# A change to a kernel

A Trainium2 kernel in Tile for eight cores. Each change is traced through the code before it is run; then its result is given, and at the end why.

## The inputs

From the reference program:

~~~python
D_MODEL = 2048
BATCH = 1
SEQ = 256
DEPTH = 2
HEAD_DIM = 64
SGU_WIDTH = D_MODEL // 2
N_SGU_HEADS = SGU_WIDTH // HEAD_DIM
SGU_HEAD_DIM = SGU_WIDTH // N_SGU_HEADS
CHUNK = 128
ATTN_WIDTH = D_MODEL - SGU_WIDTH
N_Q_HEADS = ATTN_WIDTH // HEAD_DIM
N_KV_HEADS = 4
GROUP = N_Q_HEADS // N_KV_HEADS
WINDOW = 128
BLOCK = 128
NUM_BUCKETS = 32
MAX_DISTANCE = 128
IN_WIDTH = 2 * SGU_WIDTH + N_Q_HEADS * HEAD_DIM + 2 * N_KV_HEADS * HEAD_DIM
D_FF = -(-8 * D_MODEL // (3 * 256)) * 256
EPS = 1e-6
NEG_INF = -1e30
kernel_name = "hybrid_sgu_swa_sink_trunk"
_drawn_inputs = setup_float32
def setup_float32(seed: int = 0) -> dict:
    key = jax.random.key(0)
    ks = jax.random.split(key, 20)
    f32 = jnp.float32
    nrm = lambda k, shape, sc: jax.random.normal(k, shape, f32) * sc
    gain = lambda k, shape: 1.0 + 0.02 * jax.random.normal(k, shape, f32)
    return {
        "x": jax.random.normal(ks[0], (BATCH, SEQ, D_MODEL), f32),
        "rel_bias": nrm(ks[1], (NUM_BUCKETS, N_Q_HEADS), 0.1),
        "norm1_g": gain(ks[2], (DEPTH, D_MODEL)),
        "w_in": nrm(ks[3], (DEPTH, D_MODEL, IN_WIDTH), D_MODEL ** -0.5),
        "sgu_norm_g": gain(ks[4], (DEPTH, N_SGU_HEADS, SGU_HEAD_DIM)),
        "sgu_w": nrm(ks[5], (DEPTH, N_SGU_HEADS, CHUNK, CHUNK), CHUNK ** -0.5),
        "sgu_b": gain(ks[6], (DEPTH, N_SGU_HEADS, CHUNK)),
        "q_norm_g": gain(ks[7], (DEPTH, HEAD_DIM)),
        "k_norm_g": gain(ks[8], (DEPTH, HEAD_DIM)),
        "sinks": nrm(ks[9], (DEPTH, N_Q_HEADS), 0.5),
        "out_norm_a": gain(ks[10], (DEPTH, SGU_WIDTH)),
        "out_norm_b": gain(ks[11], (DEPTH, ATTN_WIDTH)),
        "w_out": nrm(ks[12], (DEPTH, D_MODEL, D_MODEL), D_MODEL ** -0.5),
        "norm2_g": gain(ks[13], (DEPTH, D_MODEL)),
        "w_gate": nrm(ks[14], (DEPTH, D_MODEL, D_FF), D_MODEL ** -0.5),
        "w_up": nrm(ks[15], (DEPTH, D_MODEL, D_FF), D_MODEL ** -0.5),
        "w_down": nrm(ks[16], (DEPTH, D_FF, D_MODEL), D_FF ** -0.5),
    }
def setup_float32(seed=0):
    import zlib
    import numpy as np
    out = dict(_drawn_inputs(seed))
    spreads = {}
    factors = {'sgu_norm_g': 7.437,
     'sgu_b': 4.959,
     'q_norm_g': 4.72,
     'k_norm_g': 4.646,
     'out_norm_a': 3.962,
     'out_norm_b': 3.755,
     'norm2_g': 3.852,
     'sinks': 5.55}
    for name, (base, spread) in spreads.items():
        noise = np.random.default_rng([zlib.crc32(name.encode()), seed]).standard_normal(out[name].shape)
        drawn = base * np.exp(spread * noise) if base else spread * noise
        out[name] = __import__('jax').numpy.asarray(drawn.astype(out[name].dtype))
    for name, factor in factors.items():
        out[name] = (out[name] * factor).astype(out[name].dtype)
    return out
def setup_inputs():
    return {k: jnp.asarray(v).astype(jnp.bfloat16) for k, v in setup_float32(0).items()}
~~~

## The kernel

This version passes the check below. Lines that stand in the diff are not repeated here, as marked.

~~~python
import math
import ml_dtypes
import numpy as np
import concourse.bass as bass
from concourse import mybir
BF = mybir.dt.bfloat16
F32 = mybir.dt.float32
F16 = mybir.dt.float16
I32 = mybir.dt.int32
ACT = mybir.ActivationFunctionType
ALU = mybir.AluOpType
AX = mybir.AxisListType
NCORE = 8
D = 2048
KC = 16
DEPTH = 2
FF = 704
FG = ((0, 384), (384, 320))
EPS = 1e-6
NEG = -1e30
GRP = [list(range(8))]
def input_shard_spec():
    ax = ("core_a", "core_b", "hbm")
    return {
        "rel_bias": (None, ax),
        "sgu_norm_g": (None, ax, None),
        "sgu_w": (None, ax, None, None),
        "sgu_b": (None, ax, None),
        "sinks": (None, ax),
        "out_norm_a": (None, ax),
        "out_norm_b": (None, ax),
        "w_out": (None, None, ax),
        "norm2_g": (None, ax),
        "w_gate": (None, None, ax),
        "w_up": (None, None, ax),
        "w_down": (None, ax, None),
    }
def _bucket(n):
    n = np.maximum(n, 0)
    nf = np.maximum(n, 1).astype(np.float32)
    large = 16 + (np.log(nf / np.float32(16)) / np.float32(math.log(8.0)) * np.float32(16)).astype(np.int32)
    return np.where(n < 16, n, np.minimum(large, 31))
def _onehot():
    oh = np.zeros((33, 384), np.float32)
    oh[32, :] = NEG
    for i in range(128, 256):
        oh[32, i] = 0.0
        oh[int(_bucket(np.array([255 - i]))[0]), i] = 1.0
    return oh.astype(ml_dtypes.bfloat16)
def kernel(tc, ins, outs):
    nc = tc.nc
    x_in, out = ins["x"], outs[0]
    bf = ml_dtypes.bfloat16
    c_ident = nc.inline_tensor(np.eye(128, dtype=np.float32).astype(bf), name="c_ident")
    c_anti = nc.inline_tensor(np.eye(128, dtype=np.float32)[::-1].copy().astype(bf), name="c_anti")
    c_mask = nc.inline_tensor(np.triu(np.ones((128, 128), np.float32)).astype(bf), name="c_mask")
    c_oh = nc.inline_tensor(_onehot(), name="c_oh")
    scr = nc.dram_tensor("rb_scr", [2, 384], BF)
    pid = nc.sync.partition_id()
    gpid = nc.gpsimd.partition_id()
    import contextlib
    with contextlib.ExitStack() as st:
        const = st.enter_context(tc.sbuf_pool(name="const", bufs=1))
        wp = st.enter_context(tc.sbuf_pool(name="wp", bufs=1))
        sb = st.enter_context(tc.sbuf_pool(name="sb", bufs=1))
        pz = st.enter_context(tc.psum_pool(name="pz", bufs=1))
        psc = st.enter_context(tc.psum_pool(name="psc", bufs=1))
        ptp = st.enter_context(tc.psum_pool(name="ptp", bufs=2))
        pde = st.enter_context(tc.psum_pool(name="pde", bufs=4))
        xin = []
        for b in range(2):
            xt = const.tile([128, D], BF, name=f"xin{b}")
            xin.append(xt)
        xres = [const.tile([128, 256], F32, name=f"xres{b}") for b in range(2)]
        xown = [const.tile([128, 256], BF, name=f"xown{b}") for b in range(2)]
        win = [wp.tile([128, KC, 512], BF, name=f"win{l}") for l in range(1)] * 2
        wo = [wp.tile([128, KC, 256], BF, name=f"wo{l}") for l in range(1)] * 2
        wg1 = wp.tile([128, KC, 320], BF, name="wg_1")
        wu1 = wp.tile([128, KC, 320], BF, name="wu_1")
        wg = [[wp.tile([128, KC, 384], BF, name=f"wg{l}_0"), wg1] for l in range(2)]
# ... lines 81 to 100 stand in the diff
                for q in range(4):
# ... lines 102 to 120 stand in the diff
        identh = const.tile([128, 128], F16, name="identh")
        nc.gpsimd.tensor_copy(identh[:], ident[:])
        rows = const.tile([34, 128], BF, name="rows")
        nc.scalar.dma_start(out=rows[0:16, :], in_=ins["norm1_g"][0].rearrange("(c p) -> c p", p=128))
        nc.gpsimd.dma_start(
            out=rows[16:18, :], in_=ins["norm1_g"][1, bass.ds(gpid * 256, 256)].rearrange("(c p) -> c p", p=128)
        )
        nc.gpsimd.dma_start(out=rows[18:22, :], in_=ins["norm2_g"][:, :].rearrange("l (c p) -> (l c) p", p=128))
        nc.gpsimd.dma_start(out=rows[22:24, :], in_=ins["out_norm_a"][:, :])
        nc.gpsimd.dma_start(out=rows[24:26, :], in_=ins["out_norm_b"][:, :])
        for h in range(2):
            nc.gpsimd.dma_start(out=rows[26:28, 64 * h : 64 * h + 64], in_=ins["q_norm_g"][:, :])
            nc.gpsimd.dma_start(out=rows[28:30, 64 * h : 64 * h + 64], in_=ins["k_norm_g"][:, :])
        nc.gpsimd.dma_start(out=rows[30:34, :], in_=ins["sgu_b"][:, :, :].rearrange("l h t -> (l h) t"))
        anti = const.tile([128, 128], BF, name="anti")
        nc.gpsimd.dma_start(out=anti[:], in_=c_anti[:, :])
        mask = const.tile([128, 128], BF, name="mask")
        nc.gpsimd.dma_start(out=mask[:], in_=c_mask[:, :])
        oh = const.tile([33, 384], BF, name="oh")
        nc.scalar.dma_start(out=oh[:], in_=c_oh[:, :])
        relb = const.tile([33, 2], BF, name="relb")
        nc.vector.memset(relb[:], 1.0)
        nc.scalar.dma_start(out=relb[0:32, :], in_=ins["rel_bias"][:, :])
        sw = const.tile([128, 4, 128], BF, name="sw")
        nc.gpsimd.dma_start(out=sw[:], in_=ins["sgu_w"][:, :, :, :].rearrange("l h t s -> t (l h) s"))
        gs = const.tile([128, 4, 64], BF, name="gs")
        nc.gpsimd.dma_start(
            out=gs[:].rearrange("p a d -> p (a d)"),
            in_=ins["sgu_norm_g"][:, :, :].rearrange("l h d -> (l h d)").unsqueeze(0).to_broadcast([128, 256]),
        )
        snk = const.tile([128, 4], BF, name="snk")
        nc.gpsimd.dma_start(
            out=snk[:], in_=ins["sinks"][:, :].rearrange("l h -> (l h)").unsqueeze(0).to_broadcast([128, 4])
        )
        G = const.tile([128, 34], F32, name="G")
        pg = ptp.tile([128, 34], BF, name="pg", tag="tp")
        nc.tensor.transpose(pg[:], rows[:], ident[0:34, 0:34])
        nc.vector.tensor_copy(G[:], pg[:])
        SQD = math.sqrt(float(D))
        nc.vector.tensor_scalar(out=G[:, 0:22], in0=G[:, 0:22], scalar1=SQD, scalar2=None, op0=ALU.mult)
        nc.vector.tensor_scalar(out=G[:, 22:26], in0=G[:, 22:26], scalar1=32.0, scalar2=None, op0=ALU.mult)
        nc.vector.tensor_scalar(out=G[:, 28:30], in0=G[:, 28:30], scalar1=8.0, scalar2=None, op0=ALU.mult)
        gs8 = const.tile([128, 4, 64], F32, name="gs8")
        nc.gpsimd.tensor_scalar(out=gs8[:], in0=gs[:], scalar1=8.0, scalar2=None, op0=ALU.mult)
        nsnk = const.tile([128, 4], F32, name="nsnk")
        nc.vector.tensor_scalar(out=nsnk[:], in0=snk[:], scalar1=-1.0, scalar2=None, op0=ALU.mult)
        prb = ptp.tile([2, 384], F32, name="prb", tag="tp")
        nc.tensor.matmul(prb[:], lhsT=relb[:], rhs=oh[:], start=True, stop=True)
        rbs = const.tile([2, 384], BF, name="rbs")
        nc.vector.tensor_copy(rbs[:], prb[:])
        nc.scalar.dma_start(out=scr[:, :], in_=rbs[:])
        T = const.tile([128, 2, 256], BF, name="T")
        nc.scalar.dma_start(out=T[:], in_=bass.AP(scr, 0, [[1, 128], [384, 2], [1, 256]]))
        wT = const.tile([128, 4, 128], BF, name="wT")
        for i in range(4):
            pw = ptp.tile([128, 128], BF, name="pw", tag="tp")
            nc.tensor.transpose(pw[:], sw[:, i, :], ident[:])
            nc.vector.tensor_tensor(out=wT[:, i, :], in0=pw[:], in1=mask[:], op=ALU.mult)
        qTz = [const.tile([128, 2, 128], F16, name=f"qTz{b}") for b in range(2)]
        hbuf = [const.tile([128, 768], BF, name=f"h{b}") for b in range(2)]
        for b in range(2):
            nc.gpsimd.memset(qTz[b][:], 0.0)
            nc.gpsimd.memset(hbuf[b][:, 704:768], 0.0)
        mixs = [const.tile([128, 260], BF, name=f"mixs{b}") for b in range(2)]
        xs = [const.tile([128, 258], F16, name=f"xs{b}") for b in range(2)]
        part = xin
        rA = [const.tile([128, NCORE, 260], BF, name=f"rA{b}") for b in range(2)]
        rD = [const.tile([128, NCORE, 256], BF, name=f"rD{b}") for b in range(2)]
        rX = [const.tile([128, NCORE, 258], F16, name=f"rX{b}") for b in range(2)]
        fin = [const.tile([128, 256], BF, name=f"fin{b}") for b in range(2)]
        xT0 = [const.tile([128, KC, 128], F16, name=f"xT0_{b}") for b in range(2)]
        rF = [t[:].bitcast(BF).rearrange("p c t -> p (c t)").rearrange("p (r f) -> p r f", r=NCORE) for t in xT0]
        kT = [const.tile([128, 256], F16, name=f"kT{l}") for l in range(2)]
# ... lines 194 to 200 stand in the diff
            nc.vector.tensor_scalar(
                out=y[:].bitcast(I32), in0=xh[:].bitcast(I32), scalar1=-0.5, scalar2=float(0x5EF759DF), op0=ALU.mult, op1=ALU.add
            )
            for it in range(2):
                if w == 1:
                    nc.vector.scalar_tensor_tensor(out=t[:], in0=y[:], scalar=y[:], in1=xh[:], op0=ALU.mult, op1=ALU.mult)
                else:
                    nc.vector.tensor_tensor(out=t[:], in0=y[:], in1=y[:], op=ALU.mult)
                    nc.vector.tensor_tensor(out=t[:], in0=t[:], in1=xh[:], op=ALU.mult)
                nc.vector.scalar_tensor_tensor(
                    out=y[:] if it == 0 else dst, in0=t[:], scalar=-1.5, in1=y[:], op0=ALU.add, op1=ALU.mult
                )
        scl = [const.tile([128, 1], F32, name=f"scl{b}") for b in range(2)]
        eps = [const.tile([128, 1], F32, name=f"eps{b}") for b in range(2)]
        def set_eps(b):
            nc.vector.tensor_scalar(
                out=eps[b][:], in0=scl[b][:], scalar1=scl[b][:], scalar2=float(D * EPS), op0=ALU.mult, op1=ALU.mult
            )
        def xstat(b, recv):
            ss = sb.tile([128, 1], F32, name=f"ss{b}", bufs=2)
            v = recv[b][:, :, 256:258].bitcast(F32).rearrange("p r o -> p o r")
            nc.vector.tensor_reduce(out=ss[:], in_=v, axis=AX.X, op=ALU.add)
            r = sb.tile([128, 1], F32, name=f"r{b}", bufs=2)
            rstd(r[:], ss[:], D, eps=eps[b][:])
            nc.vector.tensor_tensor(out=scl[b][:], in0=scl[b][:], in1=r[:], op=ALU.mult)
            set_eps(b)
# ... lines 227 to 236 stand in the diff
                if b == 0:
                    nc.vector.tensor_scalar(out=xn[b][:, cs], in0=xin[b][:, cs], scalar1=scl[b][:], scalar2=None, op0=ALU.mult)
                else:
                    nc.scalar.activation(xn[b][:, cs], xin[b][:, cs], ACT.Copy, scale=scl[b][:])
                for i in range(4):
                    c = 4 * q + i
                    nc.tensor.transpose(px[:, i, :], xn[b][:, 128 * c : 128 * c + 128], identh[:])
                nc.vector.tensor_tensor(
                    out=xT0[b][:, 4 * q : 4 * q + 4, :],
                    in0=px[:],
# ... lines 247 to 285 stand in the diff
                scalar1=r3[:, 2:3],
# ... lines 287 to 300 stand in the diff
            nc.tensor.matmul(scv, lhsT=anti[:], rhs=T[:, :, 256 - nk : 256], start=True, stop=False, skip_group_check=True)
            for h in range(2):
                nc.tensor.matmul(
                    sc[:, h, 0:nk], lhsT=qTz[b][:, h, :], rhs=kT[l][:, 0:nk], start=False, stop=(h == 1), skip_group_check=True
                )
            nm = sb.tile([128, 2], F32, name="nm", bufs=2)
            nc.vector.tensor_reduce(out=nm[:], in_=scv, axis=AX.X, op=ALU.max, negate=True)
            nm2 = sb.tile([128, 2], F32, name="nm2", bufs=2)
            nc.vector.tensor_tensor(out=nm2[:], in0=nm[:], in1=nsnk[:, 2 * l : 2 * l + 2], op=ALU.min)
            P = sb.tile([128, 2, 256], BF, name="P", bufs=2)
            den = sb.tile([128, 2], F32, name="den", bufs=2)
            for h in range(2):
                nc.scalar.activation(
                    P[:, h, 0:nk], sc[:, h, 0:nk], ACT.Exp, bias=nm2[:, h : h + 1], accum_out=den[:, h : h + 1]
                )
# ... lines 316 to 355 stand in the diff
                    nc.tensor.matmul(
                        pv[:, h, :], lhsT=PT[:, h, j, :], rhs=vb[l][j][:], start=(j == 0), stop=(j == b)
                    )
            ob = sb.tile([128, 2, 64], BF, name="ob", bufs=2)
# ... lines 360 to 372 stand in the diff
            tx = ptp.tile([128, 2, 128], F16, name="tx", tag="tp")
            for j in range(2):
                nc.tensor.transpose(tx[:, j, :], xb[:, 128 * j : 128 * j + 128], identh[:])
            nc.vector.tensor_tensor(
                out=xs[b][:, 0:256].rearrange("p (j t) -> p j t", j=2),
                in0=tx[:],
# ... lines 379 to 386 stand in the diff
                out=ss[:], in_=rA[b][:, :, 256:260].bitcast(F32).rearrange("p r s -> p s r"), axis=AX.X, op=ALU.add
# ... lines 388 to 393 stand in the diff
                    nc.tensor.matmul(
                        y[:, 256 * half : 256 * half + 256],
                        lhsT=rA[b][:, c, 128 * half : 128 * half + 128],
                        rhs=wo[l][:, 8 * half + c, :],
# ... lines 398 to 403 stand in the diff
            )
            nc.vector.scalar_tensor_tensor(
                out=xres[b][:], in0=y[:, 256:512], scalar=rab[:, 1:2], in1=t1[:], op0=ALU.mult, op1=ALU.add
# ... lines 407 to 453 stand in the diff
            nc.vector.tensor_tensor(out=a4[:], in0=d[:, 0:4, :], in1=d[:, 4:8, :], op=ALU.add)
            a2 = sb.tile([128, 2, 256], F32, name="a2", bufs=1)
            nc.vector.tensor_tensor(out=a2[:], in0=a4[:, 0:2, :], in1=a4[:, 2:4, :], op=ALU.add)
            a1 = sb.tile([128, 256], F32, name="a1", bufs=1)
            nc.vector.tensor_tensor(out=a1[:], in0=a2[:, 0, :], in1=a2[:, 1, :], op=ALU.add)
            if l + 1 < DEPTH:
# ... lines 460 to 491 stand in the diff
~~~

## The check

Each version is built for the chip and then run in the instruction-level simulator with its race detector on. The run must end, and the outputs must be finite and agree with the reference within bounds. A version can fail by a data race, a semaphore race, a deadlock, NaN or inf, wrong values, a read of memory that it has not written, or a refusal by the build. The simulator fills memory that was never written with NaN and refuses most reads of bytes that still belong to an earlier tile. Tile gives a tile its slot at its first write; tiles of one tag take their slots in the order in which the code first writes them, while other ready work may be reordered; a deadlock over slots is found when the kernel is built.

## Change 1, to the kernel above

~~~diff
--- before.py
+++ after.py
@@ -81,20 +81,36 @@
         wu = [[wp.tile([128, KC, 384], BF, name=f"wu{l}_0"), wu1] for l in range(2)]
         wd = [wp.tile([128, 6, D], BF, name="wd")] * 2
         kvo = (pid // 2) * 64
-        def load_win(l):
-            wi = ins["w_in"][l].rearrange("(c p) n -> p c n", p=128)
-            for q in range(4):
-                cs = slice(4 * q, 4 * q + 4)
-                for i, (off, n) in enumerate(
-                    ((pid * 128, 128), (pid * 128 + 1024, 128), (pid * 128 + 2048, 128), (kvo + 3072, 64), (kvo + 3328, 64))
-                ):
-                    dst = (0, 128, 256, 384, 448)[i]
-                    nc.sync.dma_start(out=win[l][:, cs, dst : dst + n], in_=wi[:, cs, bass.ds(off, n)])
-        def load_wo(l):
+        loads = []
+        def wdma(out, in_, depth=3):
+            d = nc.sync.dma_start(out=out, in_=in_)
+            if depth and len(loads) >= depth:
+                tc.add_manual_dep(
+                    d.ins, loads[-depth].ins.name,
+                    mybir.DependencyInfo(mybir.DependencyClass.Sync, mybir.DependencyReason.DATA),
+                    reason="bounded prefetch",
+                )
+            loads.append(d)
+        def load_win(l, qs=range(4), depth=3):
+            uvq = ins["w_in"][l, :, 0:3072].rearrange("(c p) (i n) -> p c i n", p=128, i=3)
+            kv = ins["w_in"][l, :, 3072:3584].rearrange("(c p) (i n) -> p c i n", p=128, i=2)
+            for q in qs:
+                for c0 in range(4 * q, 4 * q + 4, 2):
+                    cs = slice(c0, c0 + 2)
+                    for c in range(c0, c0 + 2):
+                        wdma(
+                            win[l][:, c, 0:384].rearrange("p (i n) -> p i n", i=3),
+                            uvq[:, c, :, bass.ds(pid * 128, 128)],
+                            depth,
+                        )
+                        wdma(
+                            win[l][:, c, 384:512].rearrange("p (i n) -> p i n", i=2), kv[:, c, :, bass.ds(kvo, 64)], depth
+                        )
+        def load_wo(l, depth=3):
             w = ins["w_out"][l].rearrange("(c p) n -> p c n", p=128)
             for q in range(4):
                 cs = slice(4 * q, 4 * q + 4)
-                nc.sync.dma_start(out=wo[l][:, cs, :], in_=w[:, cs, :])
+                wdma(wo[l][:, cs, :], w[:, cs, :], depth)
         def load_gu(l, groups=(0, 1)):
             for g in groups:
                 o, n = FG[g]
@@ -102,19 +118,24 @@
                     cs = slice(4 * q, 4 * q + 4)
                     for w, t in (("w_gate", wg), ("w_up", wu)):
                         src = ins[w][l].rearrange("(c p) n -> p c n", p=128)
-                        nc.sync.dma_start(out=t[l][g][:, cs, :], in_=src[:, cs, o : o + n])
+                        wdma(t[l][g][:, cs, :], src[:, cs, o : o + n])
         def load_wd(l):
             if l == 0:
                 nc.gpsimd.memset(wd[l][64:128, 5, :], 0.0)
             for k in range(6):
                 n = 128 if k < 5 else 64
-                nc.sync.dma_start(out=wd[l][0:n, k, :], in_=ins["w_down"][l][128 * k : 128 * k + n, :])
-        for b in range(2):
-            nc.sync.dma_start(out=xin[b][:], in_=x_in[0, 128 * b : 128 * b + 128, :])
-        load_win(0)
+                for hf in range(2):
+                    wdma(
+                        wd[l][0:n, k, 1024 * hf : 1024 * hf + 1024],
+                        ins["w_down"][l][128 * k : 128 * k + n, 1024 * hf : 1024 * hf + 1024],
+                    )
+        nc.sync.dma_start(out=xin[0][:], in_=x_in[0, 0:128, :])
+        load_win(0, (0,), 0)
+        nc.sync.dma_start(out=xin[1][:], in_=x_in[0, 128:256, :])
+        load_win(0, (1, 2, 3), 0)
         for b in range(2):
             nc.sync.dma_start(out=xown[b][:], in_=x_in[0, 128 * b : 128 * b + 128, bass.ds(pid * 256, 256)])
-        load_wo(0)
+        load_wo(0, 0)
         load_gu(0)
         ident = const.tile([128, 128], BF, name="ident")
         nc.scalar.dma_start(out=ident[:], in_=c_ident[:, :])
@@ -194,7 +215,7 @@
         vb = [[const.tile([128, 64], BF, name=f"vb{l}{b}") for b in range(2)] for l in range(2)]
         def rstd(dst, src, n, eps=None):
             w = src.shape[1]
-            xh = sb.tile([128, w], F32, name="nxh", bufs=4)
+            xh = sb.tile([128, w], F32, name="nxh", bufs=6)
             y = sb.tile([128, w], F32, name="ny", bufs=4)
             t = sb.tile([128, w], F32, name="nt", bufs=4)
             nc.vector.tensor_scalar(out=xh[:], in0=src, scalar1=float(n * EPS) if eps is None else eps, scalar2=0.5, op0=ALU.add, op1=ALU.mult)
@@ -227,10 +248,17 @@
             return r
         st0 = [const.tile([128, 1], F32, name=f"st0_{b}") for b in range(2)]
         xn = [wd[0][:, b, :].bitcast(F16) for b in range(2)]
-        for b in range(2):
-            nc.scalar.activation(rD[b][:].rearrange("p r f -> p (r f)"), xin[b][:], ACT.Square, accum_out=st0[b][:])
+        hT = [const.tile([128, 6, 128], BF, name=f"hT{b}") for b in range(2)]
+        COL = 1 / 1.95
+        def start(b):
+            if b == 0:
+                nc.scalar.activation(rD[b][:].rearrange("p r f -> p (r f)"), xin[b][:], ACT.Square, accum_out=st0[b][:])
+            else:
+                nc.vector.scalar_tensor_tensor(
+                    out=rD[b][:].rearrange("p r f -> p (r f)"), in0=xin[b][:], scalar=1.0, in1=xin[b][:],
+                    op0=ALU.mult, op1=ALU.mult, accum_out=st0[b][:],
+                )
             rstd(scl[b][:], st0[b][:], D)
-            set_eps(b)
             for q in range(4):
                 px = ptp.tile([128, 4, 128], F16, name="px", tag="tp")
                 cs = slice(512 * q, 512 * q + 512)
@@ -247,39 +275,58 @@
                     in1=G[:, 4 * q : 4 * q + 4].unsqueeze(2).to_broadcast([128, 4, 128]),
                     op=ALU.mult,
                 )
+                yield 400, 0
+            set_eps(b)
             nc.gpsimd.tensor_copy(xres[b][:], xown[b][:])
-        load_wd(0)
         def lhs_x(b, l, c):
             if l == 0:
                 return xT0[b][:, c, :]
             return rX[b][:, c // 2, (c % 2) * 128 : (c % 2) * 128 + 128]
+        WIN_AT = [9000, 12000, 15000, 18000]
+        EXCH = 2200
         def stage_a(l, b):
+            if l == 0 and b == 0:
+                yield "at", WIN_AT[0]
+            if l == 0 and b == 1:
+                load_wd(0)
+            if l:
+                yield "acq", "z"
+            z = (pde if l == 0 else pz).tile([128, 512], F32, name="z", tag="de" if l == 0 else "z")
+            for q in range(4):
+                if l == 0:
+                    yield "at", WIN_AT[q]
+                for c in range(4 * q, 4 * q + 4):
+                    nc.tensor.matmul(z[:], lhsT=lhs_x(b, l, c), rhs=win[l][:, c, :], start=(c == 0), stop=(c == KC - 1))
+                if q < 3:
+                    yield 4 * 512 * COL, 0
+            if b == 1 and l + 1 < DEPTH:
+                load_win(l + 1)
+            yield 4 * 512 * COL, 100
+            yield "rel", "z"
+            return z
+        def stage_b(cc, sem, l, b, z):
+            mx = mixs[b]
+            stats = mx[:, 256:260].bitcast(F32)
             r = xstat(b, rX)[:] if l else 1.0
-            z = pz.tile([128, 512], F32, name="z", tag="z")
-            for c in range(KC):
-                nc.tensor.matmul(z[:], lhsT=lhs_x(b, l, c), rhs=win[l][:, c, :], start=(c == 0), stop=(c == KC - 1))
             uv = sb.tile([128, 256], BF, name=f"uv{b}")
             kv = sb.tile([128, 192], F32, name=f"kv{b}")
             nc.vector.tensor_scalar(out=kv[:], in0=z[:, 256:448], scalar1=r, scalar2=None, op0=ALU.mult)
-            nc.vector.tensor_scalar(out=vb[l][b][:], in0=z[:, 448:512], scalar1=r, scalar2=None, op0=ALU.mult)
-            nc.scalar.activation(uv[:], z[:, 0:256], ACT.Gelu, scale=r)
-            return uv, kv
-        def stage_b(cc, sem, l, b, uv, kv):
-            mx = mixs[b]
-            stats = mx[:, 256:260].bitcast(F32)
+            nc.scalar.activation(uv[:, 128:256], z[:, 128:256], ACT.Gelu, scale=r)
             sq = sb.tile([128, 192], F32, name="sq", bufs=2)
             nc.vector.tensor_tensor(out=sq[:], in0=kv[:, 0:192], in1=kv[:, 0:192], op=ALU.mult)
             s3 = sb.tile([128, 3], F32, name="s3", bufs=2)
             nc.vector.tensor_reduce(out=s3[:], in_=sq[:].rearrange("p (h d) -> p h d", d=64), axis=AX.X, op=ALU.add)
+            s2 = sb.tile([128, 2], F32, name="s2", bufs=2)
+            j0 = sb.tile([128, 128], BF, name="j0", bufs=2)
+            for h in range(2):
+                nc.scalar.activation(
+                    j0[:, 64 * h : 64 * h + 64], uv[:, 128 + 64 * h : 192 + 64 * h], ACT.Square, accum_out=s2[:, h : h + 1]
+                )
+            nc.scalar.activation(uv[:, 0:128], z[:, 0:128], ACT.Gelu, scale=r)
+            nc.scalar.activation(vb[l][b][:], z[:, 448:512], ACT.Copy, scale=r)
             r3 = sb.tile([128, 3], F32, name="r3", bufs=2)
             rstd(r3[:], s3[:], 64)
             qn = sb.tile([128, 4, 64], F16, name="qn", bufs=2)
-            nc.vector.tensor_tensor(
-                out=qn[:, 0:2, :],
-                in0=kv[:, 0:128].rearrange("p (h d) -> p h d", d=64),
-                in1=r3[:, 0:2].unsqueeze(2).to_broadcast([128, 2, 64]),
-                op=ALU.mult,
-            )
             nc.vector.tensor_scalar(
                 out=qn[:, 2:4, :],
                 in0=kv[:, 128:192].unsqueeze(1).to_broadcast([128, 2, 64]),
@@ -287,14 +334,31 @@
                 scalar2=None,
                 op0=ALU.mult,
             )
+            nc.vector.tensor_tensor(
+                out=qn[:, 0:2, :],
+                in0=kv[:, 0:128].rearrange("p (h d) -> p h d", d=64),
+                in1=r3[:, 0:2].unsqueeze(2).to_broadcast([128, 2, 64]),
+                op=ALU.mult,
+            )
+            yield 0, 2000
             tq = ptp.tile([128, 256], F16, name="tq", tag="tp")
+            nc.tensor.transpose(tq[:, 128:256], qn[:, 2:4, :].rearrange("p h d -> p (h d)"), identh[:])
             nc.tensor.transpose(tq[:, 0:128], qn[:, 0:2, :].rearrange("p h d -> p (h d)"), identh[:])
-            nc.tensor.transpose(tq[:, 128:256], qn[:, 2:4, :].rearrange("p h d -> p (h d)"), identh[:])
             nc.vector.tensor_scalar(
                 out=kT[l][:, 128 * b : 128 * b + 128], in0=tq[:, 128:256], scalar1=G[:, 28 + l : 29 + l], scalar2=None, op0=ALU.mult
             )
-            nc.scalar.activation(qTz[b][0:64, 0, :], tq[0:64, 0:128], ACT.Copy, scale=G[0:64, 26 + l : 27 + l])
-            nc.scalar.activation(qTz[b][64:128, 1, :], tq[64:128, 0:128], ACT.Copy, scale=G[64:128, 26 + l : 27 + l])
+            for h in range(2):
+                ps = slice(64 * h, 64 * h + 64)
+                nc.scalar.activation(qTz[b][ps, h, :], tq[ps, 0:128], ACT.Copy, scale=G[ps, 26 + l : 27 + l])
+            rv = sb.tile([128, 2], F32, name="rv", bufs=2)
+            rstd(rv[:], s2[:], 64)
+            vn = sb.tile([128, 2, 64], BF, name="vn", bufs=2)
+            for h in range(2):
+                nc.vector.scalar_tensor_tensor(
+                    out=vn[:, h, :], in0=uv[:, 128 + 64 * h : 192 + 64 * h], scalar=rv[:, h : h + 1],
+                    in1=gs8[:, 2 * l + h, :], op0=ALU.mult, op1=ALU.mult,
+                )
+            yield 256 * COL, 500
             nk = 128 * (b + 1)
             sc = psc.tile([128, 2, 256], F32, name="sc", tag="sc")
             scv = sc[:, :, 0:nk]
@@ -316,40 +380,32 @@
             es = sb.tile([128, 2], F32, name="es", bufs=2)
             nc.vector.tensor_tensor(out=es[:], in0=nm2[:], in1=nsnk[:, 2 * l : 2 * l + 2], op=ALU.subtract)
             nc.scalar.activation(es[:], es[:], ACT.Exp)
-            rd = sb.tile([128, 2], F32, name="rd", bufs=2)
-            nc.vector.tensor_tensor(out=rd[:], in0=den[:], in1=es[:], op=ALU.add)
-            nc.vector.reciprocal(rd[:], rd[:])
+            yield 2 * nk * COL, 300
+            pg2 = ptp.tile([128, 128], F32, name="pgate", tag="tp")
+            for h in range(2):
+                nc.tensor.matmul(pg2[:, 64 * h : 64 * h + 64], lhsT=wT[:, 2 * l + h, :], rhs=vn[:, h, :], start=True, stop=True)
+            oa = sb.tile([128, 2, 64], BF, name="oa", bufs=2)
+            for h in range(2):
+                nc.vector.scalar_tensor_tensor(
+                    out=oa[:, h, :], in0=pg2[:, 64 * h : 64 * h + 64], scalar=G[:, 30 + 2 * l + h : 31 + 2 * l + h],
+                    in1=uv[:, 64 * h : 64 * h + 64], op0=ALU.add, op1=ALU.mult,
+                )
+            yield 128 * COL, 600
             tp = ptp.tile([128, 2, 2, 128], BF, name="tpP", tag="tp")
             PT = sb.tile([128, 2, 2, 128], BF, name="PT", bufs=2)
             for h in range(2):
                 for j in range(b + 1):
                     nc.tensor.transpose(tp[:, h, j, :], P[:, h, 128 * j : 128 * j + 128], ident[:])
                 nc.vector.tensor_copy(PT[:, h, 0 : b + 1, :], tp[:, h, 0 : b + 1, :])
-            sv = sb.tile([128, 128], F32, name="sv", bufs=2)
-            nc.vector.tensor_tensor(out=sv[:], in0=uv[:, 128:256], in1=uv[:, 128:256], op=ALU.mult)
-            s2 = sb.tile([128, 2], F32, name="s2", bufs=2)
-            nc.vector.tensor_reduce(out=s2[:], in_=sv[:].rearrange("p (h d) -> p h d", d=64), axis=AX.X, op=ALU.add)
-            rv = sb.tile([128, 2], F32, name="rv", bufs=2)
-            rstd(rv[:], s2[:], 64)
-            vn = sb.tile([128, 2, 64], BF, name="vn", bufs=2)
-            oa = sb.tile([128, 2, 64], BF, name="oa", bufs=2)
-            pg2 = ptp.tile([128, 128], F32, name="pgate", tag="tp")
-            for h in range(2):
-                nc.vector.scalar_tensor_tensor(
-                    out=vn[:, h, :], in0=uv[:, 128 + 64 * h : 192 + 64 * h], scalar=rv[:, h : h + 1],
-                    in1=gs8[:, 2 * l + h, :], op0=ALU.mult, op1=ALU.mult,
-                )
-                nc.tensor.matmul(pg2[:, 64 * h : 64 * h + 64], lhsT=wT[:, 2 * l + h, :], rhs=vn[:, h, :], start=True, stop=True)
-            for h in range(2):
-                nc.vector.scalar_tensor_tensor(
-                    out=oa[:, h, :], in0=pg2[:, 64 * h : 64 * h + 64], scalar=G[:, 30 + 2 * l + h : 31 + 2 * l + h],
-                    in1=uv[:, 64 * h : 64 * h + 64], op0=ALU.add, op1=ALU.mult,
-                )
             j1 = sb.tile([128, 128], BF, name="j1", bufs=2)
             nc.scalar.activation(j1[:], oa[:].rearrange("p h d -> p (h d)"), ACT.Square, accum_out=stats[:, 0:1])
             ta = ptp.tile([128, 128], BF, name="ta", tag="tp")
             nc.tensor.transpose(ta[:], oa[:].rearrange("p h d -> p (h d)"), ident[:])
-            nc.vector.tensor_scalar(out=mx[:, 0:128], in0=ta[:], scalar1=G[:, 22 + l : 23 + l], scalar2=None, op0=ALU.mult)
+            rd = sb.tile([128, 2], F32, name="rd", bufs=2)
+            nc.vector.tensor_tensor(out=rd[:], in0=den[:], in1=es[:], op=ALU.add)
+            nc.vector.reciprocal(rd[:], rd[:])
+            nc.scalar.activation(mx[:, 0:128], ta[:], ACT.Copy, scale=G[:, 22 + l : 23 + l])
+            yield (256 * (b + 1) + 128) * COL, 500
             pv = ptp.tile([128, 2, 64], F32, name="pv", tag="tp")
             for h in range(2):
                 for j in range(b + 1):
@@ -360,13 +416,17 @@
             nc.vector.tensor_tensor(out=ob[:], in0=pv[:], in1=rd[:].unsqueeze(2).to_broadcast([128, 2, 64]), op=ALU.mult)
             j2 = sb.tile([128, 128], BF, name="j2", bufs=2)
             nc.scalar.activation(j2[:], ob[:].rearrange("p h d -> p (h d)"), ACT.Square, accum_out=stats[:, 1:2])
+            yield 128 * (b + 1) * COL, 400
             tb = ptp.tile([128, 128], BF, name="tb", tag="tp")
             nc.tensor.transpose(tb[:], ob[:].rearrange("p h d -> p (h d)"), ident[:])
             nc.vector.tensor_scalar(
                 out=mx[:, 128:256], in0=tb[:], scalar1=G[:, 24 + l : 25 + l], scalar2=None, op0=ALU.mult
             )
-            cc.remote_dma_broadcast_einops(rA[b][:].bitcast(F32), mx[:].bitcast(F32), remote_sem=sem, repeat="R p f -> S p R f")
+            cc.remote_dma_broadcast_einops(
+                rA[b][:].bitcast(F32), mx[:].bitcast(F32), remote_sem=sem, repeat="R p f -> S p R f"
+            )
             cc.wait_inc(sem, 16, acquire=[rA[b][:]])
+            yield 128 * COL, 300 + EXCH
         def send_x(cc, sem, b, xb, gcol):
             j3 = sb.tile([128, 256], BF, name="j3", bufs=2)
             nc.scalar.activation(j3[:], xb[:], ACT.Square, accum_out=xs[b][:, 256:258].bitcast(F32))
@@ -379,8 +439,11 @@
                 in1=G[:, gcol : gcol + 2].unsqueeze(2).to_broadcast([128, 2, 128]),
                 op=ALU.mult,
             )
-            cc.remote_dma_broadcast_einops(rX[b][:].bitcast(F32), xs[b][:].bitcast(F32), remote_sem=sem, repeat="R p f -> S p R f")
+            cc.remote_dma_broadcast_einops(
+                rX[b][:].bitcast(F32), xs[b][:].bitcast(F32), remote_sem=sem, repeat="R p f -> S p R f"
+            )
             cc.wait_inc(sem, 16, acquire=[rX[b][:]])
+            yield 256 * COL, 500 + EXCH
         def stage_c(cc, sem, l, b):
             ss = sb.tile([128, 2], F32, name="ssab", bufs=2)
             nc.vector.tensor_reduce(
@@ -388,6 +451,7 @@
             )
             rab = sb.tile([128, 2], F32, name="rab", bufs=2)
             rstd(rab[:], ss[:], 1024)
+            yield "acq", "z"
             y = pz.tile([128, 512], F32, name="y", tag="z")
             for half in range(2):
                 for c in range(8):
@@ -398,6 +462,11 @@
                         start=(c == 0),
                         stop=(c == 7),
                     )
+                if half == 0:
+                    yield 2048 * COL, 0
+            if b == 1 and l + 1 < DEPTH:
+                load_wo(l + 1)
+                load_gu(l + 1, (0,))
             t1 = sb.tile([128, 256], F32, name="t1", bufs=2)
             nc.vector.scalar_tensor_tensor(
                 out=t1[:], in0=y[:, 0:256], scalar=rab[:, 0:1], in1=xres[b][:], op0=ALU.mult, op1=ALU.add
@@ -407,47 +476,82 @@
             )
             xb = sb.tile([128, 256], F16, name="xb", bufs=2)
             nc.vector.tensor_scalar(out=xb[:], in0=xres[b][:], scalar1=scl[b][:], scalar2=None, op0=ALU.mult)
-            send_x(cc, sem, b, xb, 18 + 2 * l)
-        hT = [const.tile([128, 6, 128], BF, name=f"hT{b}") for b in range(2)]
+            yield "rel", "z"
+            yield 2048 * COL, 800
+            yield from send_x(cc, sem, b, xb, 18 + 2 * l)
         def stage_d(l, b):
-            r = xstat(b, rX)
             h = hbuf[b]
+            r = None
             for g, (o, n) in enumerate(FG):
                 pgt = pde.tile([128, 512], F32, name="pgt", tag="de")
                 put = pde.tile([128, 512], F32, name="put", tag="de")
-                for c in range(KC):
-                    lt = rX[b][:, c // 2, (c % 2) * 128 : (c % 2) * 128 + 128]
-                    nc.tensor.matmul(pgt[:, 0:n], lhsT=lt, rhs=wg[l][g][:, c, :], start=(c == 0), stop=(c == KC - 1))
-                    nc.tensor.matmul(put[:, 0:n], lhsT=lt, rhs=wu[l][g][:, c, :], start=(c == 0), stop=(c == KC - 1))
-                sg = sb.tile([128, 384], BF, name="sg", bufs=2)
-                nc.scalar.activation(sg[:, 0:n], pgt[:, 0:n], ACT.Silu, scale=r[:])
-                nc.vector.scalar_tensor_tensor(
-                    out=h[:, o : o + n], in0=put[:, 0:n], scalar=r[:], in1=sg[:, 0:n], op0=ALU.mult, op1=ALU.mult
-                )
-                th = ptp.tile([128, 3, 128], BF, name="th", tag="tp")
-                for j in range(3):
-                    nc.tensor.transpose(th[:, j, :], h[:, 384 * g + 128 * j : 384 * g + 128 * j + 128], ident[:])
-                nc.vector.tensor_copy(hT[b][:, 3 * g : 3 * g + 3, :], th[:])
+                for w, pt in ((wg, pgt), (wu, put)):
+                    for c in range(KC):
+                        lt = rX[b][:, c // 2, (c % 2) * 128 : (c % 2) * 128 + 128]
+                        nc.tensor.matmul(pt[:, 0:n], lhsT=lt, rhs=w[l][g][:, c, :], start=(c == 0), stop=(c == KC - 1))
+                        if c % 4 == 3 and c < KC - 1:
+                            yield 4 * n * COL, 0
+                    if r is None:
+                        r = xstat(b, rX)
+                    if w is wg:
+                        sg = sb.tile([128, 384], F32, name="sg", bufs=2)
+                        rh = sb.tile([128, 1], F32, name="rh", bufs=4)
+                        nc.vector.tensor_scalar(out=rh[:], in0=r[:], scalar1=0.5, scalar2=None, op0=ALU.mult)
+                        nc.scalar.activation(sg[:, 0:n], pt[:, 0:n], ACT.Tanh, scale=rh[:])
+                        gr = sb.tile([128, 384], F32, name="gr", bufs=1)
+                        nc.vector.tensor_scalar(out=gr[:, 0:n], in0=pt[:, 0:n], scalar1=rh[:], scalar2=r[:], op0=ALU.mult, op1=ALU.mult)
+                        nc.vector.scalar_tensor_tensor(
+                            out=sg[:, 0:n], in0=sg[:, 0:n], scalar=1.0, in1=gr[:, 0:n], op0=ALU.add, op1=ALU.mult
+                        )
+                        yield 4 * n * COL, 0
+                if b == 1 and g == 1 and l + 1 < DEPTH:
+                    load_gu(l + 1, (1,))
+                nc.vector.tensor_tensor(out=h[:, o : o + n], in0=put[:, 0:n], in1=sg[:, 0:n], op=ALU.mult)
+                yield 4 * n * COL, 0
+        def th_group(l, b, g):
+            h = hbuf[b]
+            th = ptp.tile([128, 3, 128], BF, name="th", tag="tp")
+            for j in range(3):
+                nc.tensor.transpose(th[:, j, :], h[:, 384 * g + 128 * j : 384 * g + 128 * j + 128], ident[:])
+            nc.scalar.copy(hT[b][:, 3 * g : 3 * g + 3, :], th[:])
         def stage_e(cc, sem, l, b):
-            pd = [pde.tile([128, 512], F32, name="pd", tag="de") for _ in range(4)]
-            for half in range(2):
-                for n in range(4):
-                    for k in range(3):
-                        kk = 3 * half + k
-                        nc.tensor.matmul(
-                            pd[n][:], lhsT=hT[b][:, kk, :], rhs=wd[l][:, kk, 512 * n : 512 * n + 512],
-                            start=(kk == 0), stop=(kk == 5),
-                        )
+            pd = [None] * 4
+            def mm(n, kk):
+                if pd[n] is None:
+                    pd[n] = pde.tile([128, 512], F32, name="pd", tag="de")
+                nc.tensor.matmul(
+                    pd[n][:], lhsT=hT[b][:, kk, :], rhs=wd[l][:, kk, 512 * n : 512 * n + 512],
+                    start=(kk == 0), stop=(kk == 5),
+                )
+            th_group(l, b, 0)
+            yield 384 * COL, 400
+            for n in range(2):
+                for k in range(3):
+                    mm(n, k)
+                yield 1536 * COL, 0
+            th_group(l, b, 1)
+            yield 384 * COL, 0
+            for n in (2, 3):
+                for k in range(3):
+                    mm(n, k)
+                yield 1536 * COL, 0
             for n in range(4):
+                for k in range(3, 6):
+                    mm(n, k)
                 dst = part[b][:, 512 * n : 512 * n + 512]
                 if n % 2 == 0:
                     nc.scalar.copy(dst, pd[n][:])
                 else:
                     nc.vector.tensor_copy(dst, pd[n][:])
+                if n < 3:
+                    yield 1536 * COL, 0
+            if b == 1 and l + 1 < DEPTH:
+                load_wd(l + 1)
             cc.remote_dma_broadcast_einops(
                 rD[b][:], part[b][:].rearrange("p (s f) -> p s f", s=8), remote_sem=sem, rearrange="R p S f -> S p R f"
             )
             cc.wait_inc(sem, 16, acquire=[rD[b][:]])
+            yield 1536 * COL, 700 + EXCH
         def stage_f(cc, sem, l, b):
             d = rD[b]
             a4 = sb.tile([128, 4, 256], F32, name="a4", bufs=1)
@@ -460,32 +564,58 @@
                 nc.vector.tensor_tensor(out=xres[b][:], in0=a1[:], in1=xres[b][:], op=ALU.add)
                 xb = sb.tile([128, 256], F16, name="xb", bufs=2)
                 nc.vector.tensor_scalar(out=xb[:], in0=xres[b][:], scalar1=scl[b][:], scalar2=None, op0=ALU.mult)
-                send_x(cc, sem, b, xb, 16)
+                yield 0, 2600
+                yield from send_x(cc, sem, b, xb, 16)
             else:
                 nc.vector.tensor_tensor(out=fin[b][:], in0=a1[:], in1=xres[b][:], op=ALU.add)
                 cc.remote_dma_broadcast_einops(rF[b], fin[b][:], remote_sem=sem, repeat="R p f -> S p R f")
                 cc.wait_inc(sem, 16, acquire=[rF[b]])
+                yield 0, 2000
+        def chain(cc, sems, b):
+            yield "at", 5000 + 3000 * b
+            yield from start(b)
+            for l in range(DEPTH):
+                z = yield from stage_a(l, b)
+                yield from stage_b(cc, next(sems), l, b, z)
+                yield from stage_c(cc, next(sems), l, b)
+                yield "bulk", 1
+                yield "acq", "de"
+                yield from stage_d(l, b)
+                yield from stage_e(cc, next(sems), l, b)
+                yield "bulk", 0
+                yield "rel", "de"
+                yield from stage_f(cc, next(sems), l, b)
+        def drive(chains):
+            n = len(chains)
+            t, ready, bulk, live, held, want = 0.0, [0.0] * n, [0] * n, [True] * n, {}, [None] * n
+            while any(live):
+                idx = [i for i in range(n) if live[i] and held.get(want[i], i) == i]
+                now = max(t, min(ready[i] for i in idx))
+                i = min((i for i in idx if ready[i] <= now), key=lambda i: (bulk[i], i))
+                if want[i]:
+                    held[want[i]] = i
+                    want[i] = None
+                try:
+                    a, d = next(chains[i])
+                except StopIteration:
+                    live[i] = False
+                    continue
+                if a == "at":
+                    ready[i] = max(ready[i], d)
+                elif a == "acq":
+                    want[i] = d
+                elif a == "rel":
+                    held.pop(d, None)
+                elif a == "bulk":
+                    bulk[i] = d
+                else:
+                    t = now + a
+                    ready[i] = t + d
         shared = [t[:] for g in (rA, rD, rX, xT0) for t in g]
         with tc.collective(replica_groups=GRP, shared_outs=shared, sems=16) as cc:
-            sems = iter(cc.sems)
-            for l in range(DEPTH):
-                uv = [stage_a(l, b) for b in range(2)]
-                for b in range(2):
-                    stage_b(cc, next(sems), l, b, *uv[b])
-                if l + 1 < DEPTH:
-                    load_win(l + 1)
-                for b in range(2):
-                    stage_c(cc, next(sems), l, b)
-                if l + 1 < DEPTH:
-                    load_wo(l + 1)
-                    load_gu(l + 1, (0,))
-                for b in range(2):
-                    stage_d(l, b)
-                    stage_e(cc, next(sems), l, b)
-                if l + 1 < DEPTH:
-                    load_gu(l + 1, (1,))
-                    load_wd(l + 1)
-                for b in range(2):
-                    stage_f(cc, next(sems), l, b)
+            it = iter(cc.sems)
+            sems = [[next(it) for _ in range(8)] for _ in range(2)]
+            with tc.manual_schedule(engines={mybir.EngineType.PE, mybir.EngineType.Pool}):
+                drive([chain(cc, iter(sems[b]), b) for b in range(2)])
         for b in range(2):
             nc.sync.dma_start(out=out[0, 128 * b : 128 * b + 128, :], in_=rF[b].rearrange("p r f -> p (r f)"))
~~~

### Trace

1. The hunks, in diff order:
   - Loads: `wdma` adds a manual Sync edge three loads back; `load_win` becomes per-chunk strided DMAs; `wd` loads come in halves; the first loads are reordered.
   - `rstd`: `nxh` goes to 6 buffers.
   - `start(b)`: scratch square into `rD[b]`, transposes into `xT0`, and `set_eps` later, all now inside the collective.
   - `stage_a`/`stage_b`: `z` moves to tag "de" for layer 0; q/k and gate work is reordered; `s2` comes from ScalarE accumulation; `sv` is gone.
   - `send_x`, `stage_c`, `stage_d`, `stage_e`, `stage_f` become generators; Silu becomes Tanh; next-layer loads are issued inside them.
   - `chain`/`drive`: two chains are interleaved at build time, with 8 semaphores each; PE and Pool are scheduled manually.

2. Do the new load slices name the same bytes? `uvq` views columns 0:3072 as i=3, n=1024, so `bass.ds(pid * 128, 128)` gives 128·pid + {0, 1024, 2048}, into destination columns 0, 128, 256. `kv` views 3072:3584 as 2×256, giving kvo+3072 and kvo+3328, into 384 and 448. Chunks 0 to 15 are each visited once. `wd` halves 0:1024 and 1024:2048 cover each row; the k=5 load covers 64 partitions and the memset covers the rest. Coverage is whole.

3. Can the manual edges form a cycle? `loads[-depth]` is read before the append, so load m is tied to load m-3, always an earlier emission. The order is win0, wo0, gu0, wd0, win1, wo1, gu1 group 0, gu1 group 1, wd1, which, apart from gu1 group 0 with tiles of its own, is also the order in which the weights fall free. No load waits on a later consumer.

4. Is `xn`, an alias of `wd[0]` rows 0 and 1, overwritten too early? `load_wd(0)` runs at the head of `stage_a(0,1)`, after `start(1)` is exhausted. Chain 0 begins at 5000 and has four yields of 400, so its last transpose is emitted near 6600, before chain 1 begins at 8000. Both aliases have been read in program order, and Tile makes the DMA wait for those reads.

5. Are shared weights replaced before chain 0 uses them? `win` is one tile for both layers. At time 18000 both chains are ready, and `min((bulk[i], i))` picks chain 0, so its last quarter precedes chain 1's, which is followed by `load_win(1)`. `wo` is reloaded in `stage_c(0,1)` after chain 1's `y`; chain 0 took "z" first. `wg1`, `wu1` and `wd` are reloaded by chain 1 while it holds "de", which chain 0 released only after its own `stage_e(0,0)`. Conversely `stage_d(1,0)` must acquire "de", so it is emitted after chain 1's reloads of group 1 and `wd`.

6. Does chain 1 read `kT[l][:, 0:256]` and `vb[l][0]` before chain 0 writes them? Layer 0: chain 0 emits the first part of `stage_b` near 19150–20100 and `tq` near 22100; chain 1's `tq` is near 22230, and its scores come 500 later. The writers precede. Layer 1: chain 0 runs f, a, b at bulk 0 while chain 1 still has about 18000 of bulk d and e, so chain 0 leads clearly.

7. PSUM: pz 1, psc 1, ptp 2, pde 4 is eight banks. Layer 0 holds two `z` in "de"; `stage_d(0,0)` takes the other two and then waits for the `z` readers. Those readers stand in the first part of `stage_b`, on ScalarE and VectorE, and need no later PE instruction. Every ptp tile and `sc` is filled and consumed between two yields, so two slots suffice.

8. `yield "rel", "z"` comes before `stage_b` reads `z`. Could the other chain take the bank in between? If `y` were emitted first, its first write would wait for release of `z`, whose readers depend only on `z` matmuls and `rX`, already ahead on the PE. No cycle results. Layer 0's release without an acquire pops nothing, since no chain is at `stage_c` by 20200.

9. Accumulation groups: the Trainium skill's PSUM page says that a `first_mm` matmul clears the bits of its whole bank in the quadrants written. `pgt`, `put` and the four `pd` each own a bank. In `y` and `pv` the first half closes before the second starts. The yields let only matmuls to other banks in between.

10. Does the new local write to `rD[b]` and `xT0` inside the collective race with peers' writes? A peer sends `rD[b]` after its `stage_e`, which needs `rX[b]` from every core, which needs `rA[b]` from every core. This core's `rA[b]` send depends on `mx`, `z`, `xT0`, `scl` and hence on `st0`, the accumulator of that very scratch instruction. `rF` comes later still, after the `xT0` readers. The chain of semaphore increments orders both.

11. Are receive buffers reused safely? The second `rX[b]` follows receipt of `rD[b]`, which this core sends only after `stage_d` consumed `rX` through `h` and `r`. The second `rA[b]` follows `rX` sent after `stage_c` read it. Each chain draws b, c, e, f twice: 8 semaphores, 16 in all, none shared.

12. Can Pool in fixed order hang? Broadcasts and waits follow one emission order, and `drive` uses no core number, so all eight cores agree. Each wait needs only broadcasts emitted before it.

13. Arithmetic: `rh` = r/2; `gr` = pt·r²/2; `sg` = (tanh(r·pt/2)+1)·gr; times `put` this equals silu(r·gate)·r·up. `xstat` still runs once per `stage_d`, so `scl` is updated once. `set_eps` stands at the end of `start`, before any `xstat`. `hbuf` 704:768 remains zero for the second `th`.

14. Operands: the new VectorE square in `start(1)` has two SBUF inputs and an fp32 accumulator column. The gate operations read at most one PSUM tensor each, and the PSUM page allows VectorE one. ScalarE copies out of PSUM are legal. `gr`, the fp32 `sg` and `j0` add under 4 KiB per partition and `sv` leaves; the main tiles sum to roughly 195 KiB, below the usable 208.

15. Forecast: nothing followed to a failure. The riskiest new access is the scratch write to `rD[b]` inside the collective, closed by `accum_out=st0[b][:]`, on which every later send of this core depends. What remains is how the builder treats manual edges and scheduling, which the printed lines do not show. A pass is expected.

Verdict before the run: it passes the check (chance of passing: 75 in 100).

### Result

The version passed the check.

## Why change 1 passed

A near version deadlocked:

~~~text
concourse.bass_interp.DeadlockException: Deadlock detected!
Tile sc_553 (needed by I-554, InstMatmult from kernel.py::361) is waiting for a slot of tag 'sc' (without tag= or offset=, a tile's tag is its name) of pool 'psc' (bufs=1); all of that tag's slots are held by sc_530.
If the tiles on a line above must be live at the same time, raise bufs= for their tag or give some of them another tag.
Core 0, ins I-555, InstMatmult from kernel.py::364 deadlocked waiting for instruction I-554, InstMatmult from kernel.py::361 to start in instruction I-555
[cut]
~~~

From that version to this one (the hunks that bear on the fault; 6 others are left out):

~~~diff
--- before.py
+++ after.py
@@ -356,9 +359,9 @@
                     in1=gs8[:, 2 * l + h, :], op0=ALU.mult, op1=ALU.mult,
                 )
+            yield 256 * COL, 500
             nk = 128 * (b + 1)
             sc = psc.tile([128, 2, 256], F32, name="sc", tag="sc")
             scv = sc[:, :, 0:nk]
             nc.tensor.matmul(scv, lhsT=anti[:], rhs=T[:, :, 256 - nk : 256], start=True, stop=False, skip_group_check=True)
-            yield 256 * COL, 500
             for h in range(2):
                 nc.tensor.matmul(
~~~

The place where the near version broke is the single score bank: `psc` has `bufs=1`, and `sc` is one tag shared by both chains. PE order is fixed by `tc.manual_schedule(...)`, so the emission order chosen by `drive` is the order in which PE must issue.

In the near version `yield 256 * COL, 500` stood after the `anti` matmul, which is the first write of `sc`. One chain could take the slot and pause. The other chain's `anti` matmul was then placed ahead of the first chain's score matmuls.

The message fits: sc_553, needed by I-554, waits for the slot held by sc_530, and I-555, at the second matmul line, waits for I-554 to start. I-555 is likely the holder's own score matmul. The slot cannot come free until the scores are read, and those matmuls stand behind the waiter.

Here the yield comes before `sc = psc.tile(...)`. The `anti` matmul, both score matmuls, the `nm` reduction and both Exp activations are emitted before the next yield. Whichever chain comes second finds every accessor of the earlier tile already ahead of it, so its wait ends. The rule comes from the message and from the check's statement on slots.

The near run shows only the `sc` cycle. That the `"acq"`/`"rel"` tokens are needed for `z` and `de` is not run.

The trace in hindsight. Step 7 decided it: `sc` is "filled and consumed between two yields", the very property the near version lacked.

Three details are false. Step 3: "load m is tied to load m-3". The 32 layer-0 `win` loads and four `wo` loads pass depth 0 and get no edge; the acyclic finding stands. Step 14: "roughly 195 KiB". Adding the printed SBUF tiles gives about 206 KiB before padding and about 207.5 KiB after it, so the margin to 208 is about 0.5 KiB, where a byte sum was due. Step 12 counts the waits among the instructions that Pool runs in order. `cc.wait_inc` by default executes nothing and holds no engine; this core's later accesses to the acquired buffer wait for the count. The finding that nothing hangs stands.

Of the later `rX[b]` writes step 11 covers only the second; each chain makes three, and the third follows the second `rA[b]`. It also leaves out the second `rD[b]`, which follows an `rX[b]` sent after `stage_f` read the first. The pass settles that the build accepts the space and manual edges and that the simulator's detector finds no race, not the chip's behaviour.

To carry over. When generators interleave two chains under a fixed engine order, check for each one-slot tag from which both chains take tiles that no yield lies between the tile's first write and the last instruction of the fixed-order engine on which its release depends, unless a token keeps the other chain out.
